# A change to a kernel

A Trainium2 kernel in raw Bass. Each change is traced through the code before it is run; then its result is given, and at the end why.

## The inputs

From the reference program:

~~~python
D_MODEL = 1024
BATCH = 1
SEQ = 256
DEPTH = 1
POOL_WINDOWS = (2, 4, 8, 16)
POOL_GROUPS = len(POOL_WINDOWS)
POOL_GROUP_W = 128
POOL_W = POOL_GROUPS * POOL_GROUP_W
GDN_HEADS = 8
GDN_DK = 128
GDN_DV = 128
GDN_W = GDN_HEADS * GDN_DK
GDN_CONV = 4
GDN_CHUNK = 64
N_BRANCH = 2
IN_SPLITS = (POOL_W,
             POOL_W + 3 * GDN_W,
             POOL_W + 4 * GDN_W,
             POOL_W + 4 * GDN_W + GDN_HEADS,
             POOL_W + 4 * GDN_W + 2 * GDN_HEADS)
IN_W = POOL_W + 4 * GDN_W + 2 * GDN_HEADS + N_BRANCH * D_MODEL
N_EXPERTS = 32
TOP_K = 4
EXPERT_HIDDEN = D_MODEL
SWIGLU_LIMIT = 7.0
SWIGLU_ALPHA = 1.702
MOE_BLOCK = 128
RMS_EPS = 1e-6
ADA_INIT_SCALE = 0.5
kernel_name = "hybrid_pool_gdn_moe_adaln"
_drawn_inputs = setup_inputs
def setup_inputs(seed: int = 0) -> dict:
    key = jax.random.key(seed)
    ks = jax.random.split(key, 26)
    L, D = DEPTH, D_MODEL
    nrm = lambda k, shape: jax.random.normal(k, shape, jnp.float32)
    fan = lambda k, shape, fan_in: nrm(k, shape) * fan_in ** -0.5
    dt = jnp.exp(jax.random.uniform(ks[11], (L, GDN_HEADS), jnp.float32,
                                    minval=math.log(1e-3), maxval=math.log(1e-1)))
    return {
        "x": nrm(ks[0], (BATCH, SEQ, D)),
        "c": nrm(ks[1], (BATCH, D)),
        "ada_w": fan(ks[2], (L, D, 6 * D), D) * ADA_INIT_SCALE,
        "ada_b": 0.01 * nrm(ks[3], (L, 6 * D)),
        "norm_mix_g": 1.0 + 0.05 * nrm(ks[4], (L, D)),
        "norm_ffn_g": 1.0 + 0.05 * nrm(ks[5], (L, D)),
        "w_in": fan(ks[6], (L, D, IN_W), D),
        "conv_w": fan(ks[7], (L, GDN_CONV, 3 * GDN_W), GDN_CONV),
        "pool_w": fan(ks[8], (L, POOL_GROUPS, POOL_GROUP_W, POOL_GROUP_W), POOL_GROUP_W),
        "pool_scale": 1.0 + 0.05 * nrm(ks[9], (L, POOL_W)),
        "a_log": jnp.log(jax.random.uniform(ks[10], (L, GDN_HEADS), jnp.float32, minval=1.0, maxval=16.0)),
        "dt_bias": dt + jnp.log(-jnp.expm1(-dt)),
        "gdn_norm_g": 1.0 + 0.05 * nrm(ks[12], (L, GDN_DV)),
        "w_pool_out": fan(ks[13], (L, POOL_W, D), POOL_W),
        "w_gdn_out": fan(ks[14], (L, GDN_W, D), GDN_W),
        "w_out": fan(ks[15], (L, D, D), D),
        "router_w": fan(ks[16], (L, D, N_EXPERTS), D),
        "router_b": 0.01 * nrm(ks[17], (L, N_EXPERTS)),
        "exp_w1": fan(ks[18], (L, N_EXPERTS, D, 2 * EXPERT_HIDDEN), D),
        "exp_b1": 0.01 * nrm(ks[19], (L, N_EXPERTS, 2 * EXPERT_HIDDEN)),
        "exp_w2": fan(ks[20], (L, N_EXPERTS, EXPERT_HIDDEN, D), EXPERT_HIDDEN),
        "exp_b2": 0.01 * nrm(ks[21], (L, N_EXPERTS, D)),
        "final_norm_g": 1.0 + 0.05 * nrm(ks[22], (D,)),
    }
def setup_inputs(seed=0):
    import zlib
    import numpy as np
    out = dict(_drawn_inputs(seed))
    spreads = {}
    factors = {'ada_b': 3.364,
     'norm_mix_g': 3.447,
     'pool_scale': 5.152,
     'a_log': 3.572,
     'gdn_norm_g': 7.455,
     'router_b': 49.232,
     'exp_b1': 64.0,
     'exp_b2': 64.0,
     'norm_ffn_g': 8.0}
    for name, (base, spread) in spreads.items():
        noise = np.random.default_rng([zlib.crc32(name.encode()), seed]).standard_normal(out[name].shape)
        drawn = base * np.exp(spread * noise) if base else spread * noise
        out[name] = __import__('jax').numpy.asarray(drawn.astype(out[name].dtype))
    for name, factor in factors.items():
        out[name] = (out[name] * factor).astype(out[name].dtype)
    return out
~~~

## The kernel

This version passes the check below. Parts that the changes do not touch are left out, as marked.

~~~python
from contextlib import ExitStack
import numpy as np
import concourse.bass as bass
from concourse import mybir
F32 = mybir.dt.float32
I32 = mybir.dt.int32
U32 = mybir.dt.uint32
ALU = mybir.AluOpType
ACT = mybir.ActivationFunctionType
AX = mybir.AxisListType
P = 128
D = 1024
S = 256
T = S // P
KC = D // P
HEADS = 8
HG = 4
HALF = P // 2
POOL_BANK = (2, 0, 1, 3)
LEVELS = (8, 16, 32, 64)
OCT = 8
WINDOWS = (2, 4, 8, 16)
POOL_W = 512
GDN_W = 1024
TAPS = 4
E = 32
TOPK = 4
SLOTS = 64
# ... lines 29 to 34 stand in the diff
ALPHA = 1.702
COL_POOL = 0
COL_QKV = POOL_W
COL_Z = COL_QKV + 3 * GDN_W
COL_BA = COL_Z + GDN_W
COL_GATE = COL_BA + 2 * HEADS
ROW_C = 0
ROW_ADA_B = 8
ROW_G1 = 56
ROW_G2 = 64
ROW_POOL = 72
ROW_GDN = 76
ROWS = 77
CONST = {}
_at = 0
for _name, _w in (("ident", P), ("ones", P), ("firsts", 1), ("causal", P), ("near", P), ("cross", P), ("strict", P), ("before", P),
                  ("octs", P), ("octs64", HALF), ("lane", OCT), ("off8T", HALF), ("off16T", HALF),
                  ("off32T", HALF), ("iota", S + 1), ("row", 1),
                  ("pick", 63), ("qscale", 1), ("count", len(WINDOWS) * 16), ("expert", E), ("sixteen", 2 * HEADS)):
    CONST[_name] = (_at, _w)
    _at += _w
CONST_W = _at
def constants():
    c = np.zeros((P, CONST_W), np.float32)
    r, q = np.meshgrid(np.arange(P), np.arange(P), indexing="ij")
    near = (r // HALF == q // HALF) & (r <= q)
    def put(name, a):
        o, w = CONST[name]
        c[:, o:o + w] = a
    put("ident", r == q)
    put("ones", 1.0)
    put("firsts", r[:, :1] % 32 == 0)
    put("causal", r <= q)
    put("near", near)
    put("cross", np.where(q < HALF, -1.0 * ((r > q) & (r < HALF)), 1.0 * near))
    put("strict", r > q)
    put("before", r < q)
    rh, qh = r[:, :HALF] % HALF, q[:, :HALF]
    for s in LEVELS[:3]:
        off = (rh // (2 * s) == qh // (2 * s)) & (qh // s % 2 == 1) & (rh // s % 2 == 0)
        put(f"off{s}T", off)
    put("octs", r // OCT == q // OCT)
    put("octs64", rh // OCT == qh // OCT)
    put("lane", r[:, :OCT] % OCT == q[:, :OCT])
    put("iota", np.arange(S + 1))
    e = np.arange(E)[None, :]
    put("expert", (r[:, :E] % SLOTS == e) & (r[:, :E] % SLOTS < E))
    put("row", np.arange(P)[:, None])
    put("sixteen", r[:, :16] % 32 == q[:, :16])
    put("pick", np.arange(63) == 31)
    put("qscale", np.where(np.arange(P) % 32 < HEADS // 4, P, 1)[:, None])
# ... lines 86 to 88 left out
def program(nc, x, c, ada_w, ada_b, norm_mix_g, norm_ffn_g, w_in, conv_w, pool_w, pool_scale, a_log,
            dt_bias, gdn_norm_g, w_pool_out, w_gdn_out, w_out, router_w, router_b, exp_w1, exp_b1,
            exp_w2, exp_b2, final_norm_g, const, out):
    with ExitStack() as ctx:
# ... lines 93 to 121 left out
        mod_dram = nc.dram_tensor("mod_rows_dram", (4, D), F32).ap()
        dealt_dram = nc.dram_tensor("dealt_rows_dram", (2, D), F32).ap()
# ... lines 124 to 128 left out
        ones = const_tile("ones")
# ... lines 130 to 199 left out
        fin_g = take(D)
# ... lines 201 to 216 left out
        bank = [ctx.enter_context(nc.psum_tensor(f"bank{i}", [P, 512], F32)) for i in range(8)]
# ... lines 218 to 236 left out
        landed = [sem(f"landed{i}") for i in range(RING)]
        upper_in = [sem(f"upper_in{i}") for i in range(2)]
        used = [sem(f"used{i}") for i in range(RING)]
# ... lines 240 to 356 left out
        pe_actT = sem("pe_actT")
        act_actT = sem("act_actT")
# ... lines 359 to 368 left out
        def cut(w, lo, n=CW):
            return w[0, :, lo:lo + n].rearrange("(c p) n -> p c n", p=P)
        def slot_as(i, c):
            return ring[:, i, :, :].rearrange("p c n -> p (c n)").rearrange("p (c n) -> p c n", c=c)
# ... lines 373 to 383 left out
        chunks += [("gate1", cut(w_in, COL_GATE + D + CW * i)) for i in range(2)]
# ... lines 385 to 390 left out
        USES = len(chunks) // RING
        assert len(chunks) % RING == 0
        w1_dram = exp_w1.rearrange("l e (p c) n -> (l e) p c n", p=P)
        w2_dram = exp_w2.rearrange("l e (b p h c) n -> (l e) b p h (c n)", b=2, h=2, p=P)
        spare = [store[:, (RING + i) * 4096:(RING + i + 1) * 4096] for i in range(2)]
        def w_slot(n, j, k):
            return ring[:, n % RING, k, j * P:(j + 1) * P]
        block = ctx.enter_context(nc.Block())
        def further_blocks(eng, body):
            eng.wait_ge(vec_route, 1)
            last = eng.value_load(blocks_i[0:1, 2 * P + E:2 * P + E + 1], min_val=E - 2, max_val=MAX_BLOCKS - 2) + 1
            with eng.Fori(1, last) as n:
                body(n)
            return last
        def at_least(eng, sem_, value):
            if not isinstance(value, int) or value > 0:
                eng.wait_ge(sem_, value)
        def expert_of(eng, n):
            return eng.value_load(blocks_i[0:1, bass.ds(n, 1)], min_val=0, max_val=E - 1)
        def first_block_of(eng, e):
            return eng.value_load(blocks_i[0:1, bass.ds(e + (2 * P - 1), 1)], min_val=1, max_val=MAX_BLOCKS - 1)
        def start_of(eng, n):
            return eng.value_load(blocks_i[0:1, bass.ds(n + P, 1)], min_val=0, max_val=S - SLOTS)
        @block.sync
        def _(sp):
            sp.dma_start(rows[ROW_C:ROW_C + 8, :], c.rearrange("b (r n) -> (b r) n", n=P)).then_inc(c_in, 16)
            sp.dma_start(consts[:, 0:2 * P + 1], const[:, 0:2 * P + 1]).then_inc(const_in, 16)
            for t in range(T):
                sp.dma_start(xt[:, t, :], x[0, t * P:(t + 1) * P, :]).then_inc(x_in, 16)
            for n, (kind, src) in enumerate(chunks):
                if n >= RING:
                    sp.wait_ge(used[n % RING], n // RING)
                dst = ring[:, n % RING, :, :]
                if kind in parts_of:
                    dst = slot_as(n % RING, parts_of[kind])
                if n in chunk_no["qkv"][:2]:
                    sp.dma_start(dst[:, 0:4, :], src[:, 0:4, :]).then_inc(upper_in[n - 2], 16)
                else:
                    sp.dma_start(dst, src).then_inc(landed[n % RING], 16)
                if n == RING - 1:
                    for m in chunk_no["qkv"][:2]:
                        sp.dma_start(ring[:, m, 4:8, :], chunks[m][1][:, 4:8, :]).then_inc(landed[m], 16)
                if n == RING - 1:
                    sp.dma_start(consts[:, 2 * P + 1:CONST_W], const[:, 2 * P + 1:CONST_W]).then_inc(tables_in, 16)
            def chunk_of(e, s):
                return w1_dram[e, :, 2 * s:2 * s + 2, :] if s < 4 else w2_dram[e, s - 4]
            def to_ring(e, places, blocks_before):
                for s in places:
                    sp.wait_ge(used[s], blocks_before + USES)
                    if isinstance(e, int) and e in (0, E - 1) and s in (3, 5):
                        sp.dma_start(slot_as(s, 2)[:, 0, :], chunk_of(e, s)[:, 0, :])\
                            .then_inc(hidden_in if s == 3 else last_in, 16)
# ... lines 443 to 450 stand in the diff
                at = slice(i * SLOTS, i * SLOTS + E)
                sp.dma_start(b1_rows[at, :], exp_b1[0][:, i * D:(i + 1) * D]).then_inc(b_in, 16)
                sp.dma_start(b2_rows[at, :], exp_b2[0][:, i * 512:(i + 1) * 512]).then_inc(b_in, 16)
# ... lines 454 to 466 stand in the diff
                cut_ = slice((i % 2) * 512, (i % 2 + 1) * 512)
                sp.wait_ge(vec_out, i + 1)
                sp.dma_start(out[0, (i // 2) * P:(i // 2 + 1) * P, cut_], fin[:, i // 2, cut_]).then_inc(out_done, 16)
            sp.wait_ge(out_done, 16 * 2 * T)
        @block.gpsimd
        def _(pool):
            pool.wait_ge(vec_hT, 1)
            pool.dma_start(pw, pool_w[0].rearrange("g p n -> p g n")).then_inc(early_in, 16)
            for i in range(2):
                pool.dma_start(wba[:, :, 16 * i:16 * i + 16], cut(w_in, COL_BA, 2 * HEADS)).then_inc(early_in, 16)
            pool.dma_start(small[:, 0:8], dt_bias[0].partition_broadcast(P)).then_inc(early_in, 16)
            pool.dma_start(small[:, 8:16], a_log[0].partition_broadcast(P)).then_inc(early_in, 16)
            pool.dma_start(rb[:, :], router_b[0].partition_broadcast(P)).then_inc(early_in, 16)
            pool.dma_start(rw[:, :, :], router_w[0].rearrange("(c p) n -> p c n", p=P)).then_inc(early_in, 16)
            for i in range(8):
                pool.wait_ge(act_silu, i + 1)
                src = qkv[:, 2 * i:2 * i + 2, :].rearrange("p a s -> p (a s)")
                nc.gpsimd.tensor_tensor(sq[:, i, :], src, src, ALU.mult).then_inc(pool_sq, 1)
            pool.wait_ge(vec_modrows, 2)
            for src, row in ((mod_rows, shift_rows), (g2_rows, scale_rows)):
                nc.gpsimd.tensor_copy(row.rearrange("r (c p) -> r p c", c=KC),
                                      src[:, :].rearrange("r (p c) -> r p c", c=KC)).then_inc(pool_dealt, 1)
            pool.wait_ge(pool_dealt, 2)
            pool.dma_start(mod_dram.rearrange("a (b n) -> (a b) n", n=512), mod_rows[:, :]).then_inc(mod_stored, 16)
            for k, row in enumerate((shift_rows, scale_rows)):
                pool.dma_start(dealt_dram[k].rearrange("(c h p) -> h c p", c=KC, h=2),
                               row[2 + 2 * k:4 + 2 * k, :].rearrange("r (c p) -> r c p", c=KC)).then_inc(mod_stored, 16)
            pool.wait_ge(mod_stored, 16 * 3)
            pool.dma_start(gt1_row, mod_dram[0].partition_broadcast(P)).then_inc(mod_stored, 16)
            for g in range(2):
                for t in range(T):
                    pool.wait_ge(vec_l, 2 * g + t + 1)
                    nc.gpsimd.tensor_tensor(oct_diag[:, t], decay[:, t], over_heads(const_tile("octs")),
                                            ALU.mult).then_inc(pool_off, 1)
                for t in range(T):
                    pool.wait_ge(act_decay, 4 * g + 2 + t + 1)
                    nc.gpsimd.tensor_tensor(decayT[:, t], decayT[:, t], over_heads(const_tile("causal")),
                                            ALU.mult).then_inc(pool_decay, 1)
                for i, s in enumerate(LEVELS[:3]):
                    for t in (range(T) if i else (1, 0)):
                        if i:
                            pool.wait_ge(pe_prod, 8 * g + 2 * (i - 1) + t + 1)
                        else:
                            pool.wait_ge(act_lT, 4 * g + 3 - 2 * t)
                        nc.gpsimd.tensor_tensor(off[:, t], lT[:, t], const_tile(f"off{s}T").unsqueeze(1)
                                                .to_broadcast([P, HG, HALF]), ALU.mult).then_inc(pool_off, 1)
            pool.wait_ge(vec_w, 2)
            for b in range(4):
                pool.wait_ge(vec_o, b + 1)
                nc.gpsimd.tensor_tensor(o_sq[:, b, :], o_flat[:, b, :], o_flat[:, b, :], ALU.mult).then_inc(pool_osq, 1)
            pool.wait_ge(mod_rows_in, 16 * 4)
# ... lines 518 to 532 stand in the diff
                          ada_b.rearrange("l (r n) -> (l r) n", n=P)).then_inc(rows_in, 16)
            for j in range(TAPS):
                act.dma_start(conv_rows[24 * j:24 * j + 24, :],
                              conv_w[0, j, :].rearrange("(r n) -> r n", n=P)).then_inc(rows_in, 16)
            for row, src, n in ((ROW_G1, norm_mix_g, 8), (ROW_G2, norm_ffn_g, 8), (ROW_POOL, pool_scale, 4),
                                (ROW_GDN, gdn_norm_g, 1)):
                act.dma_start(rows[row:row + n, :], src.rearrange("l (r n) -> (l r) n", n=P)).then_inc(rows_in, 16)
            act.dma_start(mod_rows[:, :], ada_b[0, 2 * D:6 * D].rearrange("(r n) -> r n", n=512)).then_inc(rows_in, 16)
            for b in range(4):
                act.dma_start(g2_rows[2 * b:2 * b + 2, :],
                              norm_ffn_g[0].rearrange("(r n) -> r n", n=512)).then_inc(rows_in, 16)
            act.wait_ge(pe_c, 1)
            nc.scalar.activation(c_act[:, :], bank[7][:, 0:8], ACT.Silu).then_inc(act_c, 1)
            act.wait_ge(x_in, 16 * T)
            for t in range(T):
                nc.scalar.activation(region_y[:, 4 * t:4 * t + 4, :].rearrange("p c s -> p (c s)"), xt[:, t, :],
                                     ACT.Square, accum_out=stat[:, 0, t:t + 1]).then_inc(act_xsq, 1)
            act.wait_ge(act_xsq, 2)
            act.wait_ge(vec_eps, 1)
            nc.scalar.activation(stat[:, 0, 2:4], stat[:, 0, 0:2], ACT.Sqrt, scale=1.0 / D,
                                 bias=small[:, 16:17]).then_inc(act_xsq, 1)
            for i, n in enumerate(chunk_no["ada"]):
                act.wait_ge(used[n], 1)
                at_least(act, pe_adacol, i // 2)
                nc.scalar.activation(ada_row[i % 2], bank[5][:, :], ACT.Copy).then_inc(act_adarow, 1)
            for i in range(12):
                if i == 11:
                    act.wait_ge(pe_bastrips, 1)
                    nc.scalar.activation(ba_strips, bank[5][:, 0:S], ACT.Copy).then_inc(act_bastrips, 1)
                act.wait_ge(vec_conv, i + 1)
                a = qkv[:, 2 * i:2 * i + 2, :]
                nc.scalar.activation(a, a, ACT.Silu).then_inc(act_silu, 1)
            act.wait_ge(pe_ba, 1)
            act.wait_ge(vec_ba, 1)
            nc.scalar.activation(heads_in[:, BETA], bank[4][:, 0:32].rearrange("p (t n) -> p t n", t=T)[:, :, 0:8],
                                 ACT.Sigmoid).then_inc(act_ba, 1)
            for i in range(4):
                if i == 2:
                    act.wait_ge(vec_ba, 2)
                    nc.scalar.activation(heads_in[:, EMAG], heads_in[:, MAG], ACT.Exp, scale=-1.0)
                    nc.scalar.activation(small[:, 24:32], small[:, 8:16], ACT.Exp).then_inc(act_ba, 1)
                act.wait_ge(pe_pair, 14 + i + 1)
                nc.scalar.activation(region_y[:, 2 * i:2 * i + 2, :], pair((14 + i) % 4),
                                     ACT.Sigmoid).then_inc(act_pair, 1)
            act.wait_ge(pe_ssq, 1)
            nc.scalar.activation(norms, bank[4][:, 0:S], ACT.Sqrt, scale=const_tile("qscale"),
                                 bias=small[:, 17:18]).then_inc(act_norm, 1)
            act.wait_ge(vec_g, 2)
            nc.scalar.activation(heads_in[:, EG:KDF + 1], heads_in[:, EG:KDF + 1], ACT.Exp).then_inc(act_ba, 1)
            def z_copy(i):
                act.wait_ge(pe_z, i + 1)
                nc.scalar.activation(region_z[:, 2 * i:2 * i + 2, :], pair(7), ACT.Silu).then_inc(act_z, 1)
# ... lines 585 to 587 left out
            for g in range(2):
# ... lines 589 to 597 left out
                def lT_copy(t):
                    act.wait_ge(pe_lT, 2 * g + 2 - t)
                    for half in (slice(0, HALF), slice(HALF, P)):
                        ins = nc.scalar.activation(lT[half, t], quad(3)[half, :, half], ACT.Copy)
                    ins.then_inc(act_lT, 1)
# ... lines 603 to 606 left out
                for t in (1, 0):
                    act.wait_ge(pe_nat, 2 * g + 2 - t)
                    for out_, b, what in ((kbg if t else kdec, 3 * t + 1, BEG if t else KDF), (vb, 3 * t + 2, BETA)):
                        for h in range(HG):
                            ins = nc.scalar.activation(out_[:, t, h], quad(b)[:, h], ACT.Copy,
                                                       scale=heads_in[:, what, t, HG * g + h:HG * g + h + 1])
                    ins.then_inc(act_nat2, 1)
# ... lines 614 to 616 left out
                for i, s in enumerate(LEVELS):
                    for t in range(T):
                        act.wait_ge(pe_prod, 8 * g + 2 * i + t + 1)
                        if s < HALF:
                            ins = nc.scalar.activation(off_prod[:, t], half_quad(3 * t + 1), ACT.Copy)
                        else:
                            ins = nc.scalar.activation(off_prod[HALF:P, t], half_quad(3 * t + 1)[HALF:P], ACT.Copy)
                        ins.then_inc(act_prod, 1)
# ... lines 625 to 631 left out
                for h in range(HG):
                    ins = nc.scalar.activation(o_nat[:, g, 1, h], quad(3)[:, h], ACT.Copy,
                                               scale=heads_in[:, EG, 1, HG * g + h:HG * g + h + 1])
                ins.then_inc(act_qs, 1)
# ... lines 636 to 641 left out
            for b in range(4):
                act.wait_ge(vec_ossq, b + 1)
                a = small[:, 32 + HG * b:32 + HG * (b + 1)]
                nc.scalar.activation(a, a, ACT.Sqrt, scale=1.0 / P, bias=small[:, 16:17]).then_inc(act_orms, 1)
# ... lines 646 to 661 left out
            def root(t):
                act.wait_ge(act_x1sq, 2 * t + 2)
                act.wait_ge(vec_x1part, t + 1)
                nc.scalar.activation(small[:, 20 + t:21 + t], stat[:, 1, 2 * t + 1:2 * t + 2], ACT.Sqrt, scale=1.0 / D,
                                     bias=small[:, 18 + t:19 + t]).then_inc(act_x1rms, 1)
# ... lines 667 to 684 left out
            def turned_act(n, b):
                act.wait_ge(pe_actT, 2 * n + b + 1)
                nc.scalar.activation(actT[:, b].rearrange("p c a s -> p (c a s)"), bank[b][:, 0:256],
                                     ACT.Copy).then_inc(act_actT, 1)
# ... lines 689 to 711 left out
            for t in range(T):
# ... lines 713 to 716 left out
                nc.scalar.activation(small[:, 20 + t:21 + t], stat[:, 0, 2 * t + 1:2 * t + 2], ACT.Sqrt, scale=1.0 / D,
                                     bias=small[:, 18 + t:19 + t]).then_inc(act_rms, 1)
        @block.tensor
        def _(pe):
            def arrived(n):
                pe.wait_ge(landed[n % RING], 16 * (n // RING + 1))
# ... lines 723 to 725 left out
            def carry(mm):
                if done_chunk:
                    mm.then_inc(used[done_chunk.pop() % RING], 1)
# ... lines 729 to 735 left out
            def ada_rows(i):
# ... lines 737 to 743 left out
                mm.then_inc(used[n], 1)
# ... lines 745 to 777 left out
            def ada_sum_row(n):
# ... lines 779 to 781 left out
                for half in range(2):
# ... lines 783 to 785 left out
                    mm.then_inc(pe_mod if half else used[slot], 1)
# ... lines 787 to 800 left out
            def first_pairs(i, lo):
                n = chunk_no["qkv"][i // 2]
                for a in range(2):
                    for k in range(lo, lo + 4):
# ... lines 805 to 807 left out
                        if k == lo == 4:
                            carry(mm)
                if lo:
                    mm.then_inc(pe_pair, 1)
            pe.wait_ge(upper_in[0], 16)
# ... lines 813 to 816 left out
            pe.wait_ge(upper_in[1], 16)
# ... lines 818 to 887 left out
            wp = slot_as(n % RING, 4)
# ... lines 889 to 914 left out
            def z_tile(i, a, lo=0, hi=KC):
                n = chunk_no["z"][i // 2]
                j = 2 * (i % 2) + a
                if a == 0 and lo == 0:
                    arrived(n)
                    pe.wait_ge(*((act_z, i) if i else (vec_modrows, 1)))
                for k in range(lo, hi):
                    mm = nc.tensor.matmul(pair(7)[:, a, :], w_slot(n, j, k), hT[:, k, :],
                                          start=(k == 0), stop=(k == KC - 1))
                if a and hi == KC:
# ... lines 925 to 941 left out
            for g in range(2):
                hs = [HG * g + h for h in range(HG)]
                lo, hi = slice(0, HALF), slice(HALF, P)
                for t in range(T):
# ... lines 946 to 960 left out
                    def grow(t):
                        pe.wait_ge(vec_diag, 2 * g + t + 1)
                        nc.tensor.matmul(quad(3 * t)[:, :, hi], ones[hi, :], prod[hi, t, :, hi], start=True, stop=True)
                        nc.tensor.matmul(quad(3 * t)[lo, :, lo], ones[lo, lo], prod[lo, t, :, lo],
                                         start=True, stop=True)
                        nc.tensor.matmul(quad(3 * t)[hi, :, lo], ones[lo, lo], prod[lo, t, :, hi],
# ... lines 967 to 1010 left out
                for t in range(T):
                    pe.wait_ge(vec_inv, 10 * g + t + 1)
                    pe.wait_ge(act_nat2, 2 * g + 2 - t)
                    for h in range(HG):
                        for half in (lo, hi):
# ... lines 1016 to 1018 left out
                for i, s in enumerate(LEVELS):
                    z_tile(2 * g + 1, 1, 2 * i, 2 * i + 2)
                    for t in range(T):
# ... lines 1022 to 1026 left out
                        for h in range(HG):
                            if s < HALF:
                                for half in (lo, hi):
                                    mm = nc.tensor.matmul(half_quad(3 * t + 1)[half, h], off[half, t, h], inv[half, t, h],
                                                          start=True, stop=True)
                            else:
                                mm = nc.tensor.matmul(half_quad(3 * t + 1)[hi, h], lT_cross[lo, t, h], inv[lo, t, h],
                                                      start=True, stop=True)
                        mm.then_inc(pe_prod, 1)
                    for t in range(T):
# ... lines 1037 to 1039 left out
                        if s < HALF:
                            for h in range(HG):
                                for half in (lo,) if 2 * s == HALF else (lo, hi):
                                    nc.tensor.matmul(half_quad(3 * t)[half, h], invT_half[half, t, h],
                                                     off_prod[half, t, h], start=True, stop=True)
                            for h in range(HG):
                                for half in (lo, hi):
                                    mm = nc.tensor.matmul(half_quad(3 * t + 2)[half, h], off_prod[half, t, h],
                                                          invT_half[half, t, h], start=True, stop=True)
                        else:
                            for h in range(HG):
                                mm = nc.tensor.matmul(half_quad(3 * t + 2)[lo, h], off_prod[hi, t, h],
                                                      invT[hi, t, h, hi], start=True, stop=True)
# ... lines 1053 to 1110 left out
            def mix_out(n, lo=0, hi=KC):
                t, h = n // 2, n % 2
                for k in range(lo, hi):
# ... lines 1114 to 1118 left out
                if hi == KC:
# ... lines 1120 to 1160 left out
            for t in range(T):
                mm = nc.tensor.matmul(bank[5][:, t * E:(t + 1) * E], const_tile("before"), mask[:, t, :],
                                      start=True, stop=(t == 0))
                if t:
                    mm = nc.tensor.matmul(bank[5][:, t * E:(t + 1) * E], ones, mask[:, 0, :], start=False, stop=True)
            mm.then_inc(pe_route, 1)
            for t in range(T):
                mm = nc.tensor.matmul(bank[6][0:E, 0:1], mask[:, t, :], ones[:, 0:1], start=(t == 0), stop=(t == 1))
# ... lines 1169 to 1189 left out
            def bias(n):
                pe.wait_ge(act_xT, n + 1)
                pe.wait_ge(vec_onehot, n + 1)
                for h in range(2):
                    for b in range(2):
                        nc.tensor.matmul(bank[b][h * SLOTS:(h + 1) * SLOTS, :], onehot[b * SLOTS:b * SLOTS + E, :],
                                         quads(b1_rows[b * SLOTS:b * SLOTS + E, :], h), start=True, stop=False)
            def hidden(n, q, i, b):
                c = 2 * q + i
                for h in range(2):
                    mm = nc.tensor.matmul(bank[b][h * SLOTS:(h + 1) * SLOTS, :], xT[:, c % 4, c // 4, :],
                                          quads(slot_as(q, 2)[:, i, b * D:(b + 1) * D], h),
# ... lines 1202 to 1205 left out
            def w1_chunk(n, q, e=0, last=False):
                if q < 3:
                    pe.wait_ge(landed[q], 16 * (e + USES + 1))
                    for i in range(2):
                        for b in range(2):
                            mm = hidden(n, q, i, b)
                    mm.then_inc(used[q], 1)
                    return
                pe.wait_ge(hidden_in, halves_in(e))
                if last:
                    for b in range(2):
                        hidden(n, q, 0, b)
                    pe.wait_ge(landed[q], 16 * (e + USES + 1))
                    hidden(n, q, 1, 0).then_inc(pe_hu, 1)
                    hidden(n, q, 1, 1).then_inc(used[q], 1)
                else:
                    pe.wait_ge(landed[q], 16 * (e + USES + 1))
                    for i in range(2):
                        mm = hidden(n, q, i, 0)
                    mm.then_inc(pe_hu, 1)
                    for i in range(2):
                        mm = hidden(n, q, i, 1)
                    mm.then_inc(used[q], 1)
            def w2_chunk(n, b, e, last=False):
                pe.wait_ge(act_actT, 2 * n + b + 1)
                if b:
                    pe.wait_ge(last_in, halves_in(e))
                if not last or not b:
                    pe.wait_ge(landed[4 + b], 16 * (e + USES + 1))
                for h in range(2):
                    if last and b and h:
                        pe.wait_ge(landed[5], 16 * (e + USES + 1))
                    for c in range(2):
                        for o in range(2):
                            lo = c * D + o * 512
                            mm = nc.tensor.matmul(bank[2][o * SLOTS:(o + 1) * SLOTS, :], actT[:, b, c, h, :],
                                                  slot_as(4 + b, 2)[:, h, lo:lo + 512],
                                                  start=(b + h + c == 0), stop=(b + h + c == 3))
                mm.then_inc(used[4 + b], 1)
            def combine(n, last=False):
                pe.wait_ge(vec_y, n + 1)
                pe.wait_ge(act_selT, n + 1)
                for t in range(T):
                    for h in range(2):
                        at = slice(h * SLOTS, (h + 1) * SLOTS)
                        mm = nc.tensor.matmul(bank[4 + 2 * t + h][:, :], wselT[at, t * P:(t + 1) * P], y_nat[at, :],
                                              start=False, stop=last, skip_group_check=True)
                    if last:
                        mm.then_inc(pe_moe, 1)
            def biases_out():
                pe.wait_ge(vec_route, 1)
                pe.wait_ge(vec_b2, 2)
                for t in range(T):
                    for h in range(2):
                        at = slice(h * SLOTS, h * SLOTS + E)
                        nc.tensor.matmul(bank[4 + 2 * t + h][:, :], gatewT[at, t * P:(t + 1) * P], b2_rows[at, :],
                                         start=True, stop=False, skip_group_check=True)
            def turn_sel(n):
                pe.wait_ge(vec_wsel, n + 1)
                for t in range(T):
# ... lines 1266 to 1294 stand in the diff
                turn_act(n, 0)
                keep_warm(2, 3)
                pe.wait_ge(act_selT, n + 1)
                w2_chunk(n, 0, e)
                turn_act(n, 1)
                w2_chunk(n, 1, e, last=True)
            keep_warm(2, 0)
            pe.wait_ge(pool_h2, 1)
            gather(0)
            pe.wait_ge(vec_blocks, 1)
            nc.tensor.matmul(bank[6][:, 32:32 + E], blocks_row, const_tile("causal")[0:E, 0:E],
                             start=True, stop=True).then_inc(pe_route, 1)
            turn_x(0)
            keep_warm(2, 0)
            pe.wait_ge(b_in, 16 * 4)
            bias(0)
            w1_chunk(0, 0)
            pe.wait_ge(vec_blocks, 2)
            for i in range(2):
                mm = nc.tensor.transpose(bank[6][0:1, 64 + i * P:64 + (i + 1) * P], block_cols[:, i:i + 1], ident)
            mm.then_inc(pe_route, 1)
            w1_chunk(0, 1)
            pe.wait_ge(vec_gatew, 1)
            for t in range(T):
                mm = nc.tensor.transpose(bank[2][:, t * P:(t + 1) * P], gatew_twice[:, t, :], ident)
            mm.then_inc(pe_route, 1)
            w1_chunk(0, 2)
# ... lines 1322 to 1328 stand in the diff
        @block.vector
        def _(dve):
            chain = [0]
            def link(*steps):
                for ins in steps:
                    chain[0] += 1
                    ins.then_inc(vec_chain, 1)
                dve.wait_ge(vec_chain, chain[0])
            tt, ts, stt = nc.vector.tensor_tensor, nc.vector.tensor_scalar, nc.vector.scalar_tensor_tensor
            copy, recip = nc.vector.tensor_copy, nc.vector.reciprocal
            nc.vector.memset(small[:, 16:17], EPS).then_inc(vec_eps, 1)
            dve.wait_ge(act_xsq, 3)
            link(recip(stat[:, 0, 2:4], stat[:, 0, 2:4]))
            for t in range(T):
                ts(xt[:, t, :], xt[:, t, :], stat[:, 0, 2 + t:3 + t], None, ALU.mult).then_inc(vec_xn, 1)
            dve.wait_ge(pe_rows, 1)
            copy(cols[:, :], bank[0][:, 0:ROWS]).then_inc(vec_cols, 1)
            copy(conv_cols[:, :, :], bank[0][:, 128:128 + 96].rearrange("p (j b) -> p j b", j=TAPS)).then_inc(vec_cols, 1)
            dve.wait_ge(vec_cols, 2)
            def ada_sums(n, place):
                dve.wait_ge(landed[place % RING], 16 * (place // RING + 1))
                if n > 1:
                    dve.wait_ge(pe_mod, n - 1)
                w = ring[:, place % RING, :, :]
                for k in range(KC):
                    half = ada_sum[:, n % 2, k % 2, :]
                    if k > 1:
                        dve.wait_ge(vec_adastep, KC * n + k - 1)
                        ins = stt(half, w[:, k, :], c_act[:, k:k + 1], half, ALU.mult, ALU.add)
                    else:
                        ins = ts(half, w[:, k, :], c_act[:, k:k + 1], None, ALU.mult)
                    ins.then_inc(vec_adastep, 1)
                dve.wait_ge(vec_adastep, KC * n + KC)
                tt(ada_sum[:, n % 2, 0, :], ada_sum[:, n % 2, 0, :], ada_sum[:, n % 2, 1, :], ALU.add)\
                    .then_inc(vec_ada, 1)
            for half in range(2):
                at = slice(4 * half, 4 * half + 4)
                dve.wait_ge(pe_adacol, half + 1)
                link(tt(mod[:, 0:16].rearrange("p (m f) -> p m f", m=2)[:, :, at],
                        bank[4][:, 8 * half:8 * half + 8].rearrange("p (m f) -> p m f", m=2),
                        cols[:, ROW_ADA_B:ROW_ADA_B + 16].rearrange("p (m f) -> p m f", m=2)[:, :, at], ALU.add))
                link(stt(scale1[:, at], mod[:, 8 + 4 * half:12 + 4 * half], 1.0,
                         cols[:, ROW_G1 + 4 * half:ROW_G1 + 4 * half + 4], ALU.add, ALU.mult))
                dve.wait_ge(pe_xT, half + 1)
                for f in range(4 * half, 4 * half + 4):
                    ins = ts(hT[:, f, :], turned(f), scale1[:, f:f + 1], mod[:, f:f + 1], ALU.mult, ALU.add)
                    ins.then_inc(vec_hT, 1)
            for i in range(12):
                dve.wait_ge(pe_pair, i + 1)
                src = pair(i % 4)
                for j in range(TAPS - 1, -1, -1):
                    shift = TAPS - 1 - j
                    steps = []
                    for a in range(2):
                        f = 2 * i + a
                        w = conv_cols[:, j, f:f + 1]
                        if shift == 0:
                            steps.append(ts(qkv[:, f, :], src[:, a, :], w, None, ALU.mult))
                        else:
                            steps.append(stt(qkv[:, f, shift:S], src[:, a, 0:S - shift], w, qkv[:, f, shift:S],
# ... lines 1389 to 1407 left out
            src, held = u_pool, (pool_a, pool_b)
            for i in range(4):
                dst, w = held[i % 2], 2 ** i
                link(tt(dst[:, i:4, w:S], src[:, i:4, w:S], src[:, i:4, 0:S - w], ALU.add),
                     copy(dst[:, i:4, 0:w], src[:, i:4, 0:w]))
                src = dst
# ... lines 1414 to 1416 left out
            for i, w in enumerate(WINDOWS):
                src = held[i % 2]
                link(tt(pool_b[:, i, 0:16], src[:, i, 0:16], counts[:, i, :], ALU.mult),
                     stt(pool_b[:, i, 16:S], src[:, i, 16:S], 1.0 / w, u_pool[:, i, 16:S], ALU.mult, ALU.subtract))
# ... lines 1421 to 1437 left out
            for i in range(4):
                ins = ts(y_pool[:, i, :], pair(4 + i // 2)[:, i % 2, :], cols[:, ROW_POOL + i:ROW_POOL + i + 1], None,
                         ALU.mult)
            ins.then_inc(vec_ypool, 1)
# ... lines 1442 to 1474 left out
            for g in range(2):
                def head(what, t, h):
                    return heads_in[:, what, t, HG * g + h:HG * g + h + 1]
                lo, hi = slice(0, HALF), slice(HALF, P)
                def heads(what, t):
                    return per_head(heads_in[:, what, t, HG * g:HG * g + HG])
                for t in range(T):
                    for part, at, what in ((lo, lo, GC), (lo, hi, GCX), (hi, hi, GC)):
                        ins = tt(prod[part, t, :, at], ident[part, part].unsqueeze(1).to_broadcast([HALF, HG, HALF]),
                                 heads_in[part, what, t, HG * g:HG * g + HG].unsqueeze(2)
                                 .to_broadcast([HALF, HG, HALF]), ALU.mult)
                    ins.then_inc(vec_diag, 1)
# ... lines 1487 to 1493 left out
                for t in range(T):
                    dve.wait_ge(pe_grow, 2 * g + t + 1)
                    for h in range(HG):
                        ins = ts(decay[:, t, h], quad(3 * t)[:, h], head(GC, t, h), 0.0, ALU.subtract, ALU.max)
                    ins.then_inc(vec_darg, 1)
                for t in range(T):
                    dve.wait_ge(act_decay, 4 * g + t + 1)
                    dve.wait_ge(pe_kk, 2 * g + t + 1)
                    for h in range(HG):
                        ins = stt(decay[:, t, h], quad(3 * t + 1)[:, h], head(BETA, t, h), decay[:, t, h],
                                  ALU.mult, ALU.mult)
                    ins.then_inc(vec_l, 1)
                copy(oct_all, lane.unsqueeze(1).to_broadcast([P, 2 * HG, OCT]))
                for t in range(T):
                    for h in range(HG):
                        ts(decayT[:, t, h, lo], quad(3 * t)[:, h, lo], head(GC, t, h), 0.0, ALU.subtract, ALU.min)
                        ins = ts(decayT[:, t, h, hi], quad(3 * t)[:, h, hi], head(GCX, t, h), 0.0,
                                 ALU.subtract, ALU.min)
                    ins.then_inc(vec_darg, 1)
                if g == 0:
                    dve.wait_ge(act_norm, 1)
                    nc.vector.memset(invT[hi, :, :, lo], 0.0)
# ... lines 1516 to 1536 left out
                if g == 0:
# ... lines 1538 to 1540 left out
                    for k in range(KC):
                        ins = ts(rw[:, k, :], rw[:, k, :], scale2[:, k:k + 1], None, ALU.mult)
                    ins.then_inc(vec_rbias, 1)
                for i, s in enumerate(LEVELS):
                    for t in range(T):
                        dve.wait_ge(vec_inv, 10 * g + 2 * i + t + 1)
                        dve.wait_ge(pe_corr, 8 * g + 2 * i + t + 1)
                        if 2 * s < HALF:
                            tt(inv[:, t], inv[:, t], half_quad(3 * t), ALU.subtract)
                            ins = tt(invT_half[:, t], invT_half[:, t], half_quad(3 * t + 2), ALU.subtract)
                        elif 2 * s == HALF:
                            tt(inv[lo, t], inv[lo, t], half_quad(3 * t)[lo], ALU.subtract)
                            for half in (lo, hi):
                                ins = tt(invT[half, t, :, half], invT_half[half, t], half_quad(3 * t + 2)[half],
                                         ALU.subtract)
                        else:
                            ins = ts(invT[lo, t, :, hi], half_quad(3 * t + 2)[lo], -1.0, None, ALU.mult)
                        ins.then_inc(vec_inv, 1)
# ... lines 1559 to 1596 left out
            def half_of_sum(t):
                dve.wait_ge(act_x1sq, 2 * t + 1)
                ts(small[:, 18 + t:19 + t], stat[:, 1, 2 * t:2 * t + 1], 1.0 / D, EPS, ALU.mult, ALU.add)\
# ... lines 1600 to 1635 left out
            def select(e, start):
                for t in range(T):
                    ins = ts(sel[:, t, :], slots[:, bass.ds(start, SLOTS)],
                             slot_of[:, t, bass.ds(e, 1)], None, ALU.is_equal)
                ins.then_inc(vec_sel, 1)
            def mark(e):
                ts(onehot, ones[:, 0:SLOTS], const_tile("expert")[:, bass.ds(e, 1)], None, ALU.mult)\
# ... lines 1643 to 1653 left out
            ts(blocks_row, ones[0:E, :], counts_e[:, 0:1], None, ALU.mult).then_inc(vec_blocks, 1)
# ... lines 1655 to 1682 left out
            for h in range(2):
                at = slice(h * SLOTS, h * SLOTS + E)
                ins = tt(b2_rows[at, :], b2_rows[at, :], gt2_row[at, :], ALU.mult)
            ins.then_inc(vec_b2, 1)
            dve.wait_ge(pe_route, 5)
            copy(gatewT, bank[2][:, 0:S]).then_inc(vec_b2, 1)
            def gated(n, b):
                at_least(dve, vec_act, 2 * n + b - 1)
                src = bank[b][:, :].rearrange("p (i a) -> p a i", a=2)
                ts(glu[:, b, :], src[:, 0, :], LIMIT, None, ALU.min).then_inc(vec_glu, 1)
                ts(lin[:, b, :], src[:, 1, :], LIMIT, -LIMIT, ALU.min, ALU.max).then_inc(vec_lin, 1)
# ... lines 1694 to 1700 left out
            def serve(n, last=False):
                e, start = (0, 0) if isinstance(n, int) else (expert_of(dve, n), start_of(dve, n))
                if not last:
                    e_next, start_next = expert_of(dve, n + 1), start_of(dve, n + 1)
                at_least(dve, pe_selT, n)
                for t in range(T):
                    ins = ts(wsel[:, t], slots[:, bass.ds(start, SLOTS)].unsqueeze(1).to_broadcast([P, 2, SLOTS]),
                             slot_of[:, t, bass.ds(e, 1)], gatew[:, t, bass.ds(e, 1)], ALU.is_equal, ALU.mult)
                ins.then_inc(vec_wsel, 1)
                dve.wait_ge(pe_gather, n + 1)
                if not last:
                    select(e_next, start_next)
                dve.wait_ge(pe_hu, n + 1)
                gated(n, 0)
                dve.wait_ge(used[3], n + USES + 1)
                gated(n, 1)
                if not last:
                    dve.wait_ge(pe_gather, n + 2)
                    mark(e_next)
                dve.wait_ge(used[5], n + USES + 1)
# ... lines 1721 to 1728 left out
            def half_of_squares(t):
                dve.wait_ge(act_fin, 2 * t + 1)
                ts(small[:, 18 + t:19 + t], stat[:, 0, 2 * t:2 * t + 1], 1.0 / D, EPS, ALU.mult, ALU.add)\
# ... lines 1732 to 1751 left out
_OUT = (1, S, D)
# ... lines 1753 to 1769 left out
~~~

## The check

Each version is built for the chip and then run in the instruction-level simulator with its race detector on. The run must end, and the outputs must be finite and agree with the reference within bounds. A version can fail by a data race, a semaphore race, a deadlock, NaN or inf, wrong values, a read of memory that it has not written, or a refusal by the build. The simulator fills memory that was never written with NaN and refuses most reads of bytes that still belong to an earlier tile. The race detector takes semaphore waits and drains, with what follows from them, as order. Queue order serves between TensorE's matmuls and transposes, except in the row-tile case below; on another engine it does not order a compute instruction's write after an earlier compute instruction's read, whatever the distance. It also counts as data races, when nothing orders them, two engines on one PSUM bank and 32-partition quadrant, reads included; two matmuls from different row tiles of one tiling mode into one bank and quadrant; and two Pool instructions in which different Q7 cores both read or both write the same 16 partitions, the cores being counted from each operand's start partition. A wait on an engine's compute instruction covers its earlier compute instructions. Most reads of SBUF or PSUM bytes last written under another tensor's name are refused, padding included.

## Change 1, to the kernel above

~~~diff
--- before.py
+++ after.py
@@ -29,6 +29,7 @@
 MAX_BLOCKS = E + TOPK * S // SLOTS
 RING = 6
 PLACES = RING + 2
+EARLY = 4
 CW = 512
 EPS = 1e-6
 LIMIT = 7.0
@@ -443,8 +444,8 @@
                         sp.dma_start(slot_as(s, 2)[:, 1, :], chunk_of(e, s)[:, 1, :]).then_inc(landed[s], 16)
                     else:
                         sp.dma_start(slot_as(s, 2), chunk_of(e, s)).then_inc(landed[s], 16)
-            def to_spare(i):
-                sp.dma_start(spare[i].rearrange("p (c n) -> p c n", c=2), chunk_of(1, 4 + i)).then_inc(upper_in[i], 16)
+            def to_spare(e, i):
+                sp.dma_start(spare[i].rearrange("p (c n) -> p c n", c=2), chunk_of(e, 4 + i)).then_inc(upper_in[i], 16)
             to_ring(0, range(6), 0)
             sp.wait_ge(vec_x1, 4)
             for i in range(2):
@@ -454,13 +455,18 @@
             sp.dma_start(fin_g, final_norm_g.partition_broadcast(P)).then_inc(fin_in, 16)
             sp.wait_ge(pe_mo, 4)
             sp.wait_ge(pe_logits, 2)
-            to_spare(0)
+            to_spare(1, 0)
             sp.wait_ge(pool_h2, 1)
             sp.wait_ge(vec_sel, 1)
-            to_spare(1)
+            to_spare(1, 1)
             sp.wait_ge(vec_route, 1)
             to_ring(1, range(4), first_block_of(sp, 1))
-            with sp.Fori(2, E - 1) as e:
+            for e in range(2, EARLY):
+                for i in range(2):
+                    sp.wait_ge(landed[4 + i], 16 * (e + USES))
+                    to_spare(e, i)
+                to_ring(e, range(4), first_block_of(sp, e))
+            with sp.Fori(EARLY, E - 1) as e:
                 to_ring(e, range(6), first_block_of(sp, e))
             to_ring(E - 1, range(6), first_block_of(sp, E - 1))
             for i in range(2 * T):
@@ -518,15 +524,16 @@
             pool.wait_ge(vec_h2, 1)
             nc.gpsimd.tensor_tensor(h2[:, 0, :], h2[:, 0, :], shift_row, ALU.add).then_inc(pool_h2, 1)
             pool.wait_ge(vec_route, 1)
-            before = first_block_of(pool, 1)
-            for i in range(2):
-                pool.wait_ge(upper_in[i], 16 * 2)
-                pool.wait_ge(used[4 + i], before + USES)
-                dst, src = slot_as(4 + i, 1)[:, 0, :], spare[i]
-                nc.gpsimd.tensor_tensor(dst[:, 0:16], src[:, 0:16], ones[:, 0:16], ALU.mult)
-                for lo, hi in ((16, D), (D, 2 * D), (2 * D, 3 * D), (3 * D, 4 * D)):
-                    ins = nc.gpsimd.tensor_copy(dst[:, lo:hi], src[:, lo:hi])
-                ins.then_inc(landed[4 + i], 16)
+            for e in range(1, EARLY):
+                before = first_block_of(pool, e)
+                for i in range(2):
+                    pool.wait_ge(upper_in[i], 16 * (e + 1))
+                    pool.wait_ge(used[4 + i], before + USES)
+                    dst, src = slot_as(4 + i, 1)[:, 0, :], spare[i]
+                    nc.gpsimd.tensor_tensor(dst[:, 0:16], src[:, 0:16], ones[:, 0:16], ALU.mult)
+                    for lo, hi in ((16, D), (D, 2 * D), (2 * D, 3 * D), (3 * D, 4 * D)):
+                        ins = nc.gpsimd.tensor_copy(dst[:, lo:hi], src[:, lo:hi])
+                    ins.then_inc(landed[4 + i], 16)
         @block.scalar
         def _(act):
             act.dma_start(rows[ROW_ADA_B:ROW_ADA_B + 48, :],
@@ -1266,29 +1273,31 @@
                     mm = nc.tensor.transpose(bank[2][:, t * P:(t + 1) * P],
                                              wsel[:, t].rearrange("p a s -> p (a s)"), ident)
                 mm.then_inc(pe_selT, 1)
-            def finish_block(n, e=0):
+            def begin_block(n, e):
+                bias(n)
+                w1_chunk(n, 0, e)
+                w1_chunk(n, 1, e)
+            def finish_block(n, e, e_next):
                 turn_sel(n)
                 turn_act(n, 0)
                 turn_x(n + 1)
                 turn_act(n, 1)
                 pe.wait_ge(act_selT, n + 1)
                 w2_chunk(n, 0, e)
+                pe.wait_ge(act_actT, 2 * n + 2)
+                begin_block(n + 1, e_next)
                 w2_chunk(n, 1, e)
             def serve(n):
-                e = expert_of(pe, n)
-                bias(n)
-                for q in range(4):
+                e, e_next = expert_of(pe, n), expert_of(pe, n + 1)
+                for q in (2, 3):
                     w1_chunk(n, q, e)
                 gather(n + 1)
                 combine(n - 1)
-                finish_block(n, e)
+                finish_block(n, e, e_next)
             def serve_last(n):
                 e = E - 1
-                bias(n)
-                w1_chunk(n, 0, e)
-                w1_chunk(n, 1, e)
+                w1_chunk(n, 2, e)
                 combine(n - 1)
-                w1_chunk(n, 2, e)
                 turn_sel(n)
                 w1_chunk(n, 3, e, last=True)
                 keep_warm(5, 3)
@@ -1322,7 +1331,7 @@
             w1_chunk(0, 3)
             gather(1)
             biases_out()
-            finish_block(0)
+            finish_block(0, 0, expert_of(pe, 1))
             n_last = further_blocks(pe, serve)
             serve_last(n_last)
             combine(n_last, last=True)
~~~

### Trace

1. Hunks in order.
   - Constant `EARLY = 4`.
   - SP: `to_spare` takes an expert `e` (writes `spare[i]`, increments `upper_in[i]`).
   - SP: experts 2 and 3 now load w2 through `spare`, after a wait on `landed[4+i]`. The `Fori` starts at 4.
   - Pool: the copy from spare to ring slots 4 and 5 loops over e = 1, 2, 3 (`upper_in`, `used`, `landed`).
   - PE: new `begin_block` (bias and w1 chunks 0 and 1, banks 0 and 1). `finish_block` calls it for n+1 between `w2_chunk(n, 0)` and `w2_chunk(n, 1)`. `serve` keeps q = 2, 3 and `serve_last` keeps q = 2, 3.
   - PE: block 0 calls `finish_block(0, 0, expert_of(pe, 1))`.

2. Counts on `upper_in[i]`. The qkv half load gives 16, `to_spare(1, i)` 32, `to_spare(2, i)` 48, `to_spare(3, i)` 64. Pool waits for `16 * (e + 1)`: 32, 48, 64. They agree. Each DMA is issued only after Pool consumed the previous one, as step 4 shows, so no two transfers share the count in flight.

3. Counts on `landed[4+i]`. The chunks give 16·USES and expert 0 gives 16·(USES+1); slot 5's first half goes to `last_in`, the other half to `landed[5]`. Pool gives 16·(USES+2), (USES+3), (USES+4) for e = 1, 2, 3. SP's first ring load there is expert 4, giving (USES+5). PE waits for `16 * (e + USES + 1)`, which is USES+5 for e = 4. No expert is loaded twice and none is missed. For e = 2, 3 the calls `to_ring(e, range(4), ...)` cover slots 0 to 3.

4. Can SP overwrite `spare[0]` while Pool still reads expert 1? SP waits `landed[4] >= 16 * (2 + USES)`, reached only by Pool's increment on its last copy. A wait on it covers the earlier `tensor_tensor` and copies. For e = 3 the wait is USES+3, reached by Pool's expert 2 copy. Could this wait be met by other increments? Expert 0's DMA stops at USES+1, and Pool's next increment needs the SP load that follows the wait. There is no semaphore race.

5. Pool's write into ring slot 4 for e = 2: `used[4] >= fb(2) + USES`, fb being the first block of an expert. PE has then finished `w2_chunk(fb(2)-1, 0)`, the last reader of expert 1. Slot 5 is alike with `used[5]`. SP's expert 4 DMA waits `used[4] >= fb(4) + USES`, which follows PE's reads of expert 3 and so Pool's write. Both Pool operands cover all 128 partitions, so each Q7 core keeps its own, and GpSimd touches only SBUF.

6. Does SP's wait on `landed[5]` close a cycle with PE's earlier wait on `landed[0]`? PE starts expert 2 inside `finish_block(fb(2)-1)` and needs `landed[0]` and `landed[1]` of expert 2. SP reaches that load after Pool's slot 5 copy of expert 1, which needs `used[5] = fb(1)+USES`, from `w2_chunk(fb(1)-1, 1)`. With at least one block per expert, that lies in an earlier `finish_block`. The route for expert 3 is the same, shifted: `w2_chunk(fb(2)-1, 1)` comes after `begin_block(fb(2))`, whose loads SP already issued before waiting. No cycle.

7. Expert 1: `begin_block(fb(1))` needs slots 0 and 1 of expert 1. SP loads them by `to_ring(1, range(4), ...)` with waits only on `used[0..3]`, already incremented by w1 of block fb(1)-1. A middle expert, 10: SP must first pass `used[5] >= fb(9)+USES`, given by `w2_chunk(fb(9)-1, 1)`, before `begin_block(fb(10))`. Then `used[0] >= fb(10)+USES` comes from `w1_chunk(fb(10)-1, 0)`. The last, 31, is the same; the split halves concern only slots 3 and 5, consumed after `begin_block`.

8. Banks 0 and 1. `bias(n+1)` writes them with `start=True` while block n's remaining w2 work is pending. Who still reads them? `gated(n, b)` on Vector reads, then the activated transposes are written and ACT reads `bank[b][:, 0:256]` in `turned_act`. The new `pe.wait_ge(act_actT, 2 * n + 2)` covers ACT's reads for b = 0 and 1. The Vector reads feed those same transposes and precede them. For n = 0 the value is 2, for n = 20 it is 42. The bank collision of the Trainium skill's PSUM page is thus avoided.

9. Bank 2 holds an open group across `begin_block`: `w2_chunk(n, 0)` starts it and `w2_chunk(n, 1)` stops it. The new matmuls go to banks 0 and 1. The PSUM page says `first_mm` clears bits only in its own bank and written quadrants, so the sum survives. The bias row tiles are at rows 0 and 64, each with its own bank b; the adjacent w2 matmuls use bank 2.

10. `bias(n+1)` waits `vec_onehot >= n+2`. Vector's `serve(n)` calls `mark(e_next)` after `gated(n, 1)` and `pe_gather >= n+2`, before its wait on `used[5]`. PE issues `gather(n+1)` before `finish_block`, and block 0 has `gather(1)`. So it does not depend on the deferred `w2_chunk(n, 1)`. Is `onehot` overwritten too soon? The next mark waits `pe_gather >= n+3`, issued after `bias(n+1)`.

11. `bias(n+1)` also waits `act_xT >= n+2`. `turn_x(n+1)` precedes it in PE order. ACT's exact order in its serve body is left out; the copy would have to sit behind something needing `w2_chunk(n, 1)` to hang, and no printed line shows that. Overwriting `xT` is covered: `turn_x(n+2)` still follows all four w1 chunks of n+1.

12. `w2_chunk(n, 1)` reads `actT[:, 1]`. ACT rewrites it for n+1 only after a transpose later in PE order, and the TensorE page has matmuls complete in order. `combine(n)` still waits `vec_y >= n+1` in `serve(n+1)`, before `turn_sel(n+1)` reuses bank 2.

13. Every block gets each chunk once: block 0 does 0 to 3 explicitly; blocks 1 to n_last get 0 and 1 from the preceding `finish_block`; `serve` and `serve_last` do 2 and 3. In `serve_last`, `hidden(n, q, 0, b)` continues the groups, and `combine(n-1)` between chunks uses banks 4 to 7. `used[3]` and `pe_hu` keep one increment per block.

14. `expert_of(pe, 1)` is evaluated after `biases_out()`, which waits `vec_route >= 1`, so `blocks_i` is written. In `serve(n)` the read of n+1 reaches n_last, at most 47, an entry Vector also loads. Added register use is one expert value.

15. Do the spare bytes serve another buffer during experts 2 and 3? The store's other views are left out; the printed waits before `to_spare(1, i)` end earlier uses, and no printed line writes there later.

16. Weighing: no printed fault stands. The riskiest access is the early bias write to banks 0 and 1, closed by `pe.wait_ge(act_actT, 2 * n + 2)`. The spare reuse is closed by the wait on `landed[4 + i]`. What remains is ACT's hidden order and hidden aliases of the spare. The forecast is a pass.

Verdict before the run: it passes the check (chance of passing: 83 in 100).

### Result

The version passed the check. It also gave the right result on a Trainium2 chip.

## Why change 1 passed

A near version failed with a data race:

~~~text
PsumBankConflict: PSUM bank conflict (core 0): PE WRITE(bank1) and the earlier Activation READ(bank1) both use PSUM bank 1, partitions 0-31, and nothing orders them: the earlier instruction is Activation instruction #165 and engine PE is only synchronized with Activation instructions through #164.
Prior Instruction I-743 : ACT Activation wait:S[pe_actT]>=2 out=[dt.float32@work_set+2496:[[9728, 128], [1, 256]]] in=[dt.float32@bank1_set:[[512, 128], [1, 256]], 0, 1, 0] func=ActivationFunctionType.Copy  update:S[act_actT]++1
[cut]
~~~

From that version to this one:

~~~diff
--- before.py
+++ after.py
@@ -1285,4 +1285,5 @@
                 pe.wait_ge(act_selT, n + 1)
                 w2_chunk(n, 0, e)
+                pe.wait_ge(act_actT, 2 * n + 2)
                 begin_block(n + 1, e_next)
                 w2_chunk(n, 1, e)
~~~

The riskiest place is `begin_block(n + 1, e_next)`, now issued between block n's two w2 chunks. Its `bias` starts new groups in banks 0 and 1, from which ACT's `turned_act(n, b)` reads `bank[b][:, 0:256]`. The added `pe.wait_ge(act_actT, 2 * n + 2)` keeps it right: that value is reached only by the b = 1 copy, and a wait on an ACT compute instruction covers its earlier compute instructions.

The near version lacks only that line. There PE's last wait on `act_actT` before the write is `w2_chunk(n, 0)`'s `act_actT >= 2 * n + 1`. For n = 0 that is 1, the b = 0 copy. `bias(n + 1)` then waits `act_xT >= n + 2`, an ACT copy whose place in ACT's order is left out; by the message it does not cover the b = 1 copy either. The message fits: ACT #165 waits `pe_actT >= 2`, so it is the b = 1 copy reading bank 1. PE is synchronized only through #164 and writes bank 1. The first such writer in the code is `bias(1)`, likely the one meant.

The deciding rule, that two engines may not use one PSUM bank and 32-partition quadrant unordered, comes from the check, the message and the Trainium skill's PSUM page. Before the change, `bias(n + 1)` came after `w2_chunk(n, 1)`, whose own wait is `2 * n + 2`. The passing version moves bias ahead of that wait and repeats it. The simulator pass and a correct result on the chip agree with this.

The trace in hindsight. Step 8 decided it, naming the exact line and the right values, 2 for n = 0 and 42 for n = 20. Step 2 has one false statement: "Each DMA is issued only after Pool consumed the previous one". That holds for experts 2 and 3; for expert 1 no Pool copy comes before, and SP's waits on `pe_mo`, `pe_logits`, `pool_h2` and `vec_sel` stand in front of the loads. The counts 16, 32, 48 and 64 are right. Step 11 rested on ACT's left-out order and step 15 on left-out views of `store`; step 8's claim that the Vector reads precede the transposes also needs the left-out body of `turn_act`. The clean run shows no fault from these doubts for this input.

To carry over. When matmuls of the next block move ahead of a chunk that itself waited for another engine's reads of their PSUM banks, check that a wait for the last such read, not only the first, now stands before the first moved write.
